# A change to a kernel

A Trainium2 kernel in raw Bass. Each change is traced through the code before it is run; then its result is given, and at the end why.

## The inputs

From the reference program:

~~~python
D_MODEL = 1024
BATCH = 1
SEQ = 256
DEPTH = 4
GRID_W = 64
CTX_LEN = 256
N_MIXERS = 3
EPS = 1e-6
NEG_INF = -1e30
ROPE_BASE = 10000.0
ADA_STD = 0.02
A_HEADS = 16
A_KV_HEADS = 4
A_HEAD_DIM = 64
A_WINDOW = 128
A_BLOCK = 128
A_WIDTH = A_HEADS * A_HEAD_DIM
A_KV_WIDTH = A_KV_HEADS * A_HEAD_DIM
A_IN = 2 * A_WIDTH + 2 * A_KV_WIDTH
B_HEADS = 8
B_NOPE = 128
B_ROPE = 64
B_VDIM = 128
B_Q_RANK = 256
B_KV_RANK = 128
B_BLOCK = 128
B_WIDTH = B_HEADS * B_VDIM
B_IN = B_Q_RANK + B_KV_RANK + B_ROPE + B_WIDTH
C_HEADS = 4
C_QK_DIM = 128
C_V_DIM = 256
C_QK_WIDTH = C_HEADS * C_QK_DIM
C_WIDTH = C_HEADS * C_V_DIM
C_CONV = 5
C_CHUNK = 128
C_IN = 2 * C_QK_WIDTH + 3 * C_WIDTH + 4 * C_HEADS
F_BIAS = 3.0
DEPTH_2 = 1
HEAD_DIM = 64
NSA_HEADS = 8
NSA_KV_GROUPS = 2
SWA_HEADS = 8
SWA_KV_GROUPS = 2
FOX_HEADS = 8
MIX_WIDTH = 8 * HEAD_DIM
N_BRANCH = 3
Q_BLOCK = 128
CMP_LEN = 32
CMP_STRIDE = 16
CMP_HIDDEN = 256
SLC_LEN = 64
SLC_TOPK = 8
NSA_WINDOW = 256
SWA_WINDOW = 128
def setup_inputs(seed=0):
    out = dict(first_inputs(seed))
    for name, value in second_inputs(seed + 1).items():
        if name != "x":
            out[name + "_2"] = value
    return out
def setup_inputs(seed=0):
    import zlib
    import numpy as np
    out = dict(_drawn_inputs(seed))
    spreads = {}
    factors = {'l0_sink': 8.0,
     'l1_g_qa': 3.462,
     'l3_sink': 8.0,
     'norm_mix_2': 3.319,
     'qk_gain_2': 5.247,
     'cmp_pos_2': 4.487,
     'sinks_2': 22.164,
     'conv_b_2': 6.197,
     'norm_ffn_2': 4.503}
    for name, (base, spread) in spreads.items():
        noise = np.random.default_rng([zlib.crc32(name.encode()), seed]).standard_normal(out[name].shape)
        drawn = base * np.exp(spread * noise) if base else spread * noise
        out[name] = jnp.asarray(drawn.astype(out[name].dtype))
    for name, factor in factors.items():
        out[name] = (out[name] * factor).astype(out[name].dtype)
    return out
~~~

## The kernel

This version passes the check below. Parts that the changes do not touch are left out, as marked.

~~~python
from contextlib import ExitStack
import numpy as np
import concourse.bass as bass
from concourse import mybir
F32 = mybir.dt.float32
ALU = mybir.AluOpType
ACT = mybir.ActivationFunctionType
AX_X = mybir.AxisListType.X
P = 128
D = 1024
DC = D // P
SEQ = 256
LT = SEQ // P
TILES = 2 * LT
HALF = 512
STRIP = 32
BLOCK = DC * HALF
RING = 3
# ... lines 19 to 23 left out
PADS = 6
# ... lines 25 to 29 left out
B_HEADS, B_NOPE, B_ROPE, B_V = 8, 128, 64, 128
B_QR, B_KVR = 256, 128
C_HEADS, C_QK, C_V, C_TAPS = 4, 128, 256, 5
HEADS2, DIM2 = 8, 64
# ... lines 34 to 39 stand in the diff
SC_PARTS = 8
HEADS_TURNED = (12, 14, 18)
P_ORDER = [(0, 0), (1, 0), (0, 1), (1, 1)] + [(b, t) for b in range(2, 7) for t in range(2)]
EARLY = 4
START_BANKS = [0, 1] + [4, 5, 6, 7, 2, 3, 0, 1]
TURNED_EARLY = 6
SWAPS = 4
# ... lines 47 to 49 left out
KINDS = ("window", "latent", "mlstm", "window")
NEXT = (1, 2, 3, "s")
MODULATION_STEPS = [("ada", _i, 8, 3 * _i) for _i in range(4)] + [("turn", 0, 0, 11)]
BESIDE = {0: [("z", 1, 4, 0), ("z", 2, 4, 2), ("z", 3, 4, 4), ("ada", 0, 8, 6), ("ada", 1, 8, 9), ("z", 4, 4, 10),
              ("z", 5, 4, 14), ("z", 6, 4, 16), ("ada", 2, 8, 18), ("z", 7, 4, 19), ("ada", 3, 8, 22), ("turn", 0, 0, 24)],
          1: MODULATION_STEPS, 2: MODULATION_STEPS, 3: [("z", _i, 4, 2 * _i - 2) for _i in range(1, 8)]}
# ... lines 56 to 59 left out
def weight_blocks():
    blocks = []
    blocks += [(f"0 ada {i}", BLOCK) for i in range(EARLY)]
    for layer, kind in enumerate(KINDS):
        if kind == "window":
            names = ("q0", "ada 4", "q1", "ada 5", "kv", "z0") if layer == 0 else ("q0", "q1", "kv", "z0")
            blocks += [(f"{layer} {n}", BLOCK) for n in names]
            blocks += [(f"{layer + (what == 'ada')} {what}{'' if what == 'z' else ' '}{i}", BLOCK) for what, i in BESIDE_BLOCKS[layer]]
        elif kind == "latent":
            blocks += [(f"{layer} down", BLOCK), (f"{layer} z0", BLOCK), (f"{layer} z1", BLOCK),
                       (f"{layer} uq", 2 * B_HEADS * (B_NOPE + B_ROPE)),
                       (f"{layer} ukv", B_HEADS * (B_NOPE + B_V))]
        else:
            blocks += [(f"{layer} v0", BLOCK), (f"{layer} gates", DC * 16)]
            blocks += [(f"{layer} {n}", BLOCK) for n in ("qk0", "qk1", "v1", "o0", "o1", "z0", "z1")]
        if kind != "window":
            blocks += [(f"{layer + 1} ada {i}", BLOCK) for i in range(EARLY)]
        if layer + 1 < len(KINDS):
            blocks += [(f"{layer} out0", BLOCK), (f"{layer + 1} ada 4", BLOCK), (f"{layer} out1", BLOCK), (f"{layer + 1} ada 5", BLOCK)]
        else:
            blocks += [(f"{layer} out0", BLOCK), (f"{layer} out1", BLOCK)]
    blocks += [(f"s p{i}", BLOCK) for i in range(6)] + [("s small", DC * 32), ("s p6", BLOCK)]
    blocks += [("s m0", BLOCK), ("s cmp_k", BLOCK), ("s cmp_v", BLOCK), ("s m1", BLOCK), ("s cmp_w2", 4 * DIM2)]
# ... lines 83 to 89 stand in the diff
WINDOW_QKV = {3: [("q", _c) for _c in range(8)] + [("k", 0), ("k", 1)] + [("v", _t) for _t in range(4)]}
WINDOW_QKV[0] = WINDOW_QKV[3][8:]
LATENT_Q = [entry for _c in range(4) for entry in (("rope", _c), ("nope", 2 * _c), ("nope", 2 * _c + 1))]
QK_TURNS = [(4, 5), (6, 7), (18,), (8, 9), (10, 11), (12, 13), (14, 15), (0, 1), (2, 3), (16, 17)]
# ... lines 94 to 123 left out
        last = layer == len(KINDS) - 1
# ... lines 125 to 173 left out
STAGES = {}
# ... lines 175 to 185 left out
BANK_OF, BEFORE, _holder, _last = [], [], {}, -1
# ... lines 187 to 197 left out
    elif _g in BESIDE_GROUPS:
# ... lines 199 to 204 left out
V_UPTO = [0]
# ... lines 206 to 225 left out
def build(nc, dram, out):
    with ExitStack() as ctx:
# ... lines 228 to 230 left out
        def flag(name):
            if name not in sems:
                sems[name] = ctx.enter_context(nc.semaphore(name.replace(" ", "_")))
            return sems[name]
        ring = sbuf("ring", [P, RING, BLOCK])
# ... lines 236 to 260 left out
        X, XN, HT, QT, KT, V, Z, R = (region(i) for i in range(8))
# ... lines 262 to 269 left out
        down = V[:, 0:4 * 384].rearrange("p (t n) -> p t n", t=TILES)
# ... lines 271 to 286 left out
        near = XN.rearrange("p (u n) -> p u n", n=P)
        decay_rows = [[probs[:, 0, 0:HALF], probs[:, 1, 0:HALF]], [probs[:, 2, 0:HALF], probs_t[:, 0, :]], [HT[:, 0:HALF], HT[:, HALF:2 * HALF]]]
        decay_turned = HT[:, 2 * HALF:4 * HALF].rearrange("p (s n) -> p s n", s=2)
        oT = feats(R)
        neg_top, floor = logf, gsum
        gate_logits, small_logits = probs_t[0:16, 1, :], probs_t[:, 1, 0:SEQ]
        hT2 = HT[:, 0:2048].rearrange("p (c t) -> p c t", c=DC)
        qk = region(3, 2)[:, 0:2 * 2432].rearrange("p (t n) -> p t n", t=LT)
        vv = KT[:, 768:768 + 2 * 1184].rearrange("p (t n) -> p t n", t=LT)
        qkT = region(5, 2)[:, 0:19 * SEQ].rearrange("p (c t) -> p c t", c=19)
        squares = [(X[:, 2048:4096], XN[:, 3200:3584]), (HT[:, 2048:4096], XN[:, 3584:3968])]
        branch_rows = Z[:, 768:768 + 2 * PAIRS * 260].rearrange("p (s n) -> p s n", s=2 * PAIRS)
        branch_turned = Z[:, 2328:2328 + PAIRS * HALF].rearrange("p (s n) -> p s n", s=PAIRS)
        o2T = QT[:, 0:3072].rearrange("p (c t) -> p c t", c=12)
        bias = R.rearrange("p (h j) -> p h j", h=16)
        rev_hot = XN[0:BUCKETS, 2048:2432]
        rev_mask = XN[0:16, 2432:2816]
        rev = XN[0:16, 2816:3200]
        merge = [[arena[:, 4096 * m + 2048 + D * t:4096 * m + 2048 + D * (t + 1)] for t in range(LT)]
                 for m in range(3)]
        merged = XN[:, 0:2048].rearrange("p (t n) -> p t n", t=LT)
        mergedT = hT2
        act = region(3, 2)[:, 0:FFC * SEQ].rearrange("p (c t) -> p c t", c=FFC)
# ... lines 310 to 315 stand in the diff
        hid = KT[:, 3136:3136 + 512].rearrange("p (w n) -> p w n", w=2)
        hidT = KT[:, 3648:3648 + 120].rearrange("p (w k n) -> p w k n", w=2, k=2)
        kc = KT[0:30, 3768:3832]
        vc = KT[0:N_CMP, 3832:3960].rearrange("p (g d) -> p g d", g=2)
        kcT = KT[:, 3960:3975]
# ... lines 321 to 325 left out
        negc_rows = [XN[64 * e:64 * e + 8, 0:2048].rearrange("p (r t) -> p r t", r=8) for e in range(2)]
        negcT = [probs_t[64 * e:64 * e + 8, 0, 0:SEQ] for e in range(2)]
        cst = lambda i: consts[:, P * i:P * (i + 1)]
        ident, turn, ones, upto, since = (cst(i) for i in range(5))
        cos, sin = consts[:, 6 * P:6 * P + SEQ], consts[:, 6 * P + SEQ:]
        vcol = lambda name: vec[:, VECTORS[name][0]:VECTORS[name][0] + VECTORS[name][1]]
# ... lines 332 to 338 stand in the diff
        far_scratch = nc.dram_tensor("far_scratch", (8, 8), F32, kind="Internal").ap()
        parts_made, parts_v, parts_a, sums_made = flag("parts_made"), flag("parts_v"), flag("parts_a"), flag("sums_made")
        made, saved_v, saved_a = flag("made"), flag("saved_by_vector"), flag("saved_by_scalar")
        weights_in = [flag(f"weights_in_{i}") for i in range(RING)]
# ... lines 343 to 355 left out
        def wait_saved(eng, stage, upto_group=None):
            groups = groups_of(stage)
            by_v, by_a = saved_counts(groups[-1 if upto_group is None else upto_group - 1] + 1)
# ... lines 359 to 364 left out
        def rows(t):
            return slice(t * P, (t + 1) * P)
        attention = {}
        window, first_pair, n_pairs = {}, {}, 0
        for layer in (0, 3):
            pairs = []
# ... lines 371 to 382 left out
        for t in range(TILES):
            lat = t < LT
            keys = slice(0, 2 * SEQ) if lat else slice(SEQ, 2 * SEQ)
            for h in range(B_HEADS):
                at, cols = slice(64 * (h % 2), 64 * (h % 2) + 64), slice(B_V * h, B_V * (h + 1))
# ... lines 388 to 395 left out
        for kind in ("sliding", "forget", "selected"):
            for t in (1, 0):
                n = P * (t + 1)
                for q in range(2):
                    for part in ("selected", "window") if kind == "selected" else (kind,):
                        i = ("selected", "window", "sliding", "forget").index(part)
                        values = []
                        for j in range(2):
# ... lines 404 to 409 left out
                            branch_pairs.append(dict(
                                part=part, t=t, n=n, heads=heads, queries=qc, keys=kc_at,
# ... lines 412 to 415 left out
                        branch_quads.append(dict(
                            part=part, t=t, first=part != "window", last=part != "selected",
# ... lines 418 to 498 left out
        def beside(layer):
            products, turns, tanhs, z_saves, ada_saves = {}, {}, {}, {}, {}
            for what, i, per_step, start in BESIDE[layer]:
# ... lines 502 to 509 left out
                elif i == EARLY - 1:
# ... lines 511 to 528 left out
                                   vcol(gain)[:, 4 * (i % 2) + j:4 * (i % 2) + j + 1], None) for j in range(4)]
        def turned_qk(i, ps):
            gain_of = lambda c: half_gain[:, 8 + c // 4:9 + c // 4] if c < 12 else \
                vcol("gain")[:, (5 if c < 16 else 1 if c < 18 else 3):][:, 0:1]
# ... lines 533 to 538 stand in the diff
        def _(pe):
            mm = nc.tensor.matmul
            def begin(g):
                assert g == groups_begun[0], (g, groups_begun, GROUP_STAGE[g])
                groups_begun[0] += 1
                return free_bank(g)
            def free_bank(g):
# ... lines 546 to 551 left out
                return bank[BANK_OF[g]]
            def weights(name):
                i = BLOCK_AT[name]
                pe.wait_ge(weights_in[i % RING], 16 * (i // RING + 1))
                return ring[:, i % RING, :]
            def project(g, pairs, out=None, stop_inc=True):
                ps = begin(g)
                dst = ps[0:pairs[0][0].shape[1], 0:pairs[0][1].shape[1]]
                for k, (a, b) in enumerate(pairs):
                    last = mm(dst, a, b, start=(k == 0), stop=(k == len(pairs) - 1))
# ... lines 562 to 585 left out
            def modulation_products(layer, i, done=True):
                which, blocks = modulation_of(i)
# ... lines 588 to 593 left out
                for k in range(DC):
                    if (layer, i) == (0, 0) and k % (DC // 2) == 0:
                        pe.wait_ge(flag("first_half_in") if k == 0 else weights_in[0], 16)
# ... lines 597 to 607 left out
            def modulation_turn(layer, which):
                g, n = modulation_group(layer, "turn" if which == "early" else "late turn"), 2 * EARLY if which == "early" else 4
                pe.wait_ge(saved_v, V_UPTO[modulation_group(layer, which) + 1])
# ... lines 611 to 671 left out
            def cumulated():
# ... lines 673 to 676 left out
                mm(ps[:, 8:16], upto, logf[:, 1, :], start=False, stop=True).then_inc(made, 1)
# ... lines 678 to 727 left out
            def branch_products(i):
                m, half, t = branch_of[i]
                pe.wait_ge(b_saved, 8 * (BRANCH_ORDER.index(m) + 1))
# ... lines 731 to 872 left out
            def attend_window(layer):
                pairs, p0 = window[layer], first_pair[layer]
# ... lines 875 to 892 left out
                def outputs(k):
# ... lines 894 to 898 left out
                    dst = o_bank[(k0 + k) % 2]
# ... lines 900 to 967 left out
            def seven_products(layer, b, between=None):
                at, g = FIRST_QUAD[layer] + b, STAGES[f"{layer} quads"][b]
                w = weights(f"{layer} {QUADS[layer][b]}").rearrange("p (k n) -> p k n", k=DC)
                t1, t2, t4 = weight_sums[layer][b]
                s1, s2, s3, s4 = token_sums[layer]
                by_feature = QUADS[layer][b][0] == "q"
                def product(i, tokens, columns):
                    for j in range(2):
                        for k in range(4):
                            if at == 0 and i < 2 and j == 0:
                                wait_saved(pe, "0 hT", 4 * i + k + 1)
                            left, right = (columns, tokens) if by_feature else (tokens, columns)
# ... lines 980 to 984 left out
                product(0, part_of(hT, 0, 0), part_of(w, 0, 0)).then_inc(parts_made, 1)
                product(1, part_of(hT, 0, 1), part_of(w, 0, 1)).then_inc(parts_made, 1)
# ... lines 987 to 993 left out
                product(2, s2, t2).then_inc(parts_made, 1)
                if b:
                    pe.wait_ge(saved_v, V_UPTO[STAGES[f"{layer} quads"][b - 1] + 1])
                product(3, s1, t1).then_inc(parts_made, 1)
                pe.wait_ge(parts_a, at + 1)
                pe.wait_ge(sums_made, 4 * at + 3)
                product(4, s3, part_of(w, 1, 0)).then_inc(parts_made, 1)
                pe.wait_ge(parts_v, 6 * at + 1)
                product(5, s4, part_of(w, 1, 1)).then_inc(parts_made, 1)
# ... lines 1003 to 1005 left out
                product(6, part_of(hT, 1, 1), t4).then_inc(made, 1)
                weights_done()
            def output_projection(layer, tiles):
                groups, src = y_groups(layer), oT if KINDS[layer] == "mlstm" else qT
# ... lines 1010 to 1052 left out
            for layer, kind in enumerate(KINDS):
# ... lines 1054 to 1086 left out
                elif kind == "latent":
# ... lines 1088 to 1110 left out
                    groups = list(groups_of(f"{layer} v"))
# ... lines 1112 to 1118 left out
                else:
# ... lines 1120 to 1131 left out
                    pe.wait_ge(saved_v, V_UPTO[g + 1])
# ... lines 1133 to 1142 left out
                    groups = list(groups_of(f"{layer} z"))
# ... lines 1144 to 1157 left out
            groups = groups_of("s p")
            for at, (i, t) in enumerate(P_ORDER):
# ... lines 1160 to 1166 left out
                if (i, t) == (6, 0):
                    wait_saved(pe, "s p", 12)
                    pe.wait_ge(saved_v, V_UPTO[STAGES["s small logits"][0] + 1])
# ... lines 1170 to 1195 left out
            groups = groups_of("s out")
            for t in range(LT):
                wait_tile("s yT", t)
                for half in range(2):
                    token_major([groups[2 * t + half]], f"s out{half}", mergedT, [t])
# ... lines 1201 to 1207 left out
            def gated_products(f, ps, cols, parts=range(2)):
                w = weights(f"s ff{f // 2}")
                for part in parts:
                    for k in range(DC):
                        a = k * HALF + SEQ * part + P * (f % 2)
                        last = mm(ps[:, SEQ * part + cols.start:SEQ * part + cols.stop], w[:, a:a + P], hT2[:, k, cols],
                                  start=(k == 0), stop=(k == DC - 1))
                return last
            groups = groups_of("s ff")
            wait_tile("s h2T", 0)
            gated_products(0, free_bank(groups[0]), rows(0))
            gated_products(1, free_bank(groups[1]), rows(0), (0,))
            turn_tile("s h2T", 1, 4 * 4 + LT)
            gated_products(1, bank[BANK_OF[groups[1]]], rows(0), (1,))
            wait_tile("s h2T", 1)
            for f, g in enumerate(groups):
# ... lines 1224 to 1247 stand in the diff
            steps = flag("vector_step")
            taken = [0]
            def step(ins):
                taken[0] += 1
                return ins.then_inc(steps, 1)
            def settle():
                dve.wait_ge(steps, taken[0])
            def wait_made(g):
                dve.wait_ge(made, g + 1)
                return bank[BANK_OF[g]]
            def save(stage, outputs, part=None):
                for i, g in enumerate(groups_of(stage)):
                    if not owner(g, "v") or (part is not None and i not in part):
                        continue
                    ps = wait_made(g)
                    for dst, src, by, plus in outputs(i, ps):
                        if by is None:
                            last = vec_op.tensor_copy(dst, src)
                        elif plus is None:
                            last = vec_op.tensor_scalar(dst, src, by, None, ALU.mult)
                        else:
                            last = vec_op.tensor_scalar(dst, src, by, plus, ALU.mult, ALU.add)
# ... lines 1270 to 1281 left out
            def beside_step(layer, i):
                z_saves, ada_saves = beside(layer)[3:5]
                if i in z_saves:
                    gate_feature_values(layer, LT if layer == 3 else TILES, z_saves[i])
                    dve.wait_ge(saved_v, V_UPTO[z_group(layer, z_saves[i]) + 1])
                if i in ada_saves:
                    save_modulation(layer + 1, ada_saves[i])
            def scale_columns(layer):
                dve.wait_ge(saved_v, V_UPTO[modulation_group(layer, "turn") + 1])
# ... lines 1291 to 1294 left out
            def scale_gates(layer):
                dve.wait_ge(saved_v, V_UPTO[modulation_group(layer, "late turn") + 1])
# ... lines 1297 to 1321 left out
            def rotate(a, b):
                for i in range(a, b):
                    dst, other = swaps[i][2], swapped[:, i % SWAPS, :]
# ... lines 1325 to 1328 left out
                    vec_op.tensor_tensor(dst, dst, other, ALU.add).then_inc(flag("rotated"), 1)
# ... lines 1330 to 1340 left out
            def attend_window(layer):
                pairs, p0 = window[layer], first_pair[layer]
# ... lines 1343 to 1420 left out
            def save_cumulated_turn():
# ... lines 1422 to 1425 left out
                dve.wait_ge(saved_v, V_UPTO[g + 1])
# ... lines 1427 to 1450 left out
            def compressed_maxima():
                dve.wait_ge(saved_v, V_UPTO[STAGES["s sc"][0] + 1])
# ... lines 1453 to 1458 left out
                for t in (1, 0):
                    vec_op.tensor_tensor(cscore[:, t], cscore[:, t], cstat[:, t, 0, :].unsqueeze(2).broadcast_to([P, HEADS2, N_CMP]),
                                         ALU.subtract).then_inc(flag("cshift_ready"), 1)
# ... lines 1462 to 1480 left out
            def save_branch(i):
                (m, half, t), g = branch_of[i], STAGES["s branch"][i]
                cols = slice(HALF * half, HALF * (half + 1))
# ... lines 1484 to 1486 left out
                dst = merged[:, t, cols] if m == BRANCH_ORDER[0] else branch_tmp
                vec_op.scalar_tensor_tensor(dst, merge[m][t][:, cols], 1.0, ps[:, :], ALU.add, ALU.mult).then_inc(saved_v, 1)
                if m != BRANCH_ORDER[0]:
                    dve.wait_ge(saved_v, V_UPTO[g + 1])
# ... lines 1491 to 1556 left out
            def finish_log_forget(rows_of, target, value):
                dve.wait_ge(flag("softplus"), value)
                dve.wait_ge(flag("forget_ready"), value)
                vec_op.tensor_tensor(target, target, rows_of, ALU.subtract).then_inc(flag("logf_ready"), 1)
            def add_tokens(layer):
                wait_saved(dve, f"{layer} hT")
                s1, s2, s3, s4 = token_sums[layer]
# ... lines 1564 to 1568 left out
                vec_op.tensor_tensor(s4, part_of(hT, 0, 1), s2, ALU.subtract).then_inc(flag("token_sums_ready"), 1)
            def combine(layer, b, between):
# ... lines 1571 to 1573 left out
                def add(dst, i, term, have):
                    dve.wait_ge(parts_v, 6 * at + have)
                    return vec_op.scalar_tensor_tensor(dst, pair_of(part_bank(layer, b, i)[:, :]), scale, term, ALU.mult, ALU.add)
                if b:
                    dve.wait_ge(saved_v, V_UPTO[STAGES[f"{layer} quads"][b - 1] + 1])
# ... lines 1579 to 1598 left out
            def mlstm(layer):
# ... lines 1600 to 1605 left out
                dve.wait_ge(saved_v, V_UPTO[g + 1])
# ... lines 1607 to 1611 left out
                vec_op.memset(Z[:, 0:PADS * 520], 0.0).then_inc(flag("pad_cleared"), 1)
# ... lines 1613 to 1615 left out
                def convolve(c, taps):
                    w = lambda j: vcol("conv")[:, C_TAPS * c + j:C_TAPS * c + j + 1]
                    pad, dst = qk_pad[:, c % PADS], qT[:, c, :].rearrange("p (s t) -> p s t", s=2)
                    for j in taps:
                        if j == 0:
                            dve.wait_ge(parts_v, 6 * (FIRST_QUAD[layer] + c // 4) + 6)
                            dve.wait_ge(saved_v, V_UPTO[STAGES[f"{layer} quads"][c // 4] + 1])
# ... lines 1623 to 1672 left out
                dve.wait_ge(saved_v, V_UPTO[g + 1])
# ... lines 1674 to 1707 left out
                def products(i):
# ... lines 1709 to 1711 left out
                    for d in range(2):
                        row, cols = decay_rows[i % 3][d], q["used"][d]
# ... lines 1714 to 1725 left out
                def both_directions(i):
                    q, s = decay[i], 2 * i % SLOTS
                    d = 1 - q["base"]
                    base, other, cols = decay_rows[i % 3][q["base"]], decay_rows[i % 3][d], q["used"][d]
# ... lines 1730 to 1732 left out
                def save_output(i):
                    q = decay[i]
                    cols = slice(C_V * q["h"], C_V * (q["h"] + 1))
# ... lines 1736 to 1738 left out
                def normalise_head(j):
                    t, h = j // C_HEADS, j % C_HEADS
                    dve.wait_ge(flag("roots_done"), root_at[f"{layer} head {j}"])
                    cols = slice(C_V * h, C_V * (h + 1))
                    vec_op.scalar_tensor_tensor(o[:, t, cols], o[:, t, cols], rstd[:, 16 + 4 * t + h:17 + 4 * t + h],
                                                z[:, t, cols], ALU.mult, ALU.mult).then_inc(flag("heads_normed"), 1)
# ... lines 1745 to 1766 left out
            def residual(layer, tiles):
                groups = y_groups(layer)
                def gated(i):
                    half, t = i // tiles, i % tiles
                    ps = wait_made(groups[i])
                    dve.wait_ge(flag("y_squared"), y_before[layer] + i + 1)
                    cols = slice(HALF * half, HALF * (half + 1))
                    vec_op.tensor_tensor(y[:, t, cols], ps[:, :], gate_rows[:, t // LT, cols], ALU.mult).then_inc(saved_v, 1)
# ... lines 1775 to 1779 left out
                for t in range(tiles):
# ... lines 1781 to 1784 left out
                    dve.wait_ge(saved_v, V_UPTO[groups[tiles + t] + 1])
# ... lines 1786 to 1806 left out
            for layer, kind in enumerate(KINDS):
# ... lines 1808 to 1849 left out
                elif kind == "latent":
# ... lines 1851 to 1853 left out
                    wait_saved(dve, f"{layer} down")
# ... lines 1855 to 1858 left out
                    def open_gate(b, i):
                        k = 4 * b + i
                        dst = quad_target(layer, b, *((0, 0), (1, 1), (0, 1), (1, 0))[i])
                        dve.wait_ge(flag("z_tanh"), z_before[layer] + k + 1)
                        dve.wait_ge(parts_v, 6 * (FIRST_QUAD[layer] + b) + min(6, (1, 5, 6, 7)[i]))
                        if i == 3:
                            dve.wait_ge(saved_v, V_UPTO[STAGES[f"{layer} quads"][b] + 1])
# ... lines 1866 to 1920 left out
            dve.wait_ge(saved_v, V_UPTO[STAGES["s small"][0] + 1])
# ... lines 1922 to 1948 left out
            for i, g in enumerate(groups_of("s out")):
                t, half = i // 2, i % 2
                cols = slice(HALF * half, HALF * (half + 1))
                ps = wait_made(g)
                vec_op.tensor_tensor(x[:, t, cols], x[:, t, cols], ps[:, :], ALU.add).then_inc(saved_v, 1)
# ... lines 1954 to 1961 left out
            for f, g in enumerate(groups_of("s ff")):
                ps = wait_made(g)
                w = lambda j: vcol("ff_conv")[:, 3 * f + j:3 * f + j + 1]
                dst = ff_pre[:, f % 2, :]
                step(vec_op.tensor_scalar(dst, ps[:, 0:SEQ], w(2), vcol("ff_bias")[:, f:f + 1], ALU.mult, ALU.add))
                settle()
                step(vec_op.scalar_tensor_tensor(dst[:, 1:SEQ], ps[:, 0:SEQ - 1], w(1), dst[:, 1:SEQ], ALU.mult, ALU.add))
                settle()
                vec_op.scalar_tensor_tensor(dst[:, 2:SEQ], ps[:, 0:SEQ - 2], w(0), dst[:, 2:SEQ], ALU.mult, ALU.add)\
# ... lines 1971 to 1981 stand in the diff
            def wait_made(g):
                sc.wait_ge(made, g + 1)
                return bank[BANK_OF[g]]
            def save(stage, outputs, part=None):
                for i, g in enumerate(groups_of(stage)):
                    if not owner(g, "a") or (part is not None and i not in part):
                        continue
                    ps = wait_made(g)
                    for dst, src, by, plus in outputs(i, ps):
                        if by is None:
                            last = act_op(dst, src, ACT.Copy)
                        else:
                            last = act_op(dst, src, ACT.Identity, bias=0.0 if plus is None else plus, scale=by)
# ... lines 1995 to 2023 left out
            def attend_window(layer):
                pairs, p0 = window[layer], first_pair[layer]
# ... lines 2026 to 2069 left out
            def attend_branches():
# ... lines 2071 to 2078 left out
                def save_turned(i):
# ... lines 2080 to 2083 left out
                    act_op(branch_turned[:, i % PAIRS, 0:w], turned_bank[i % 2][:, 0:w], ACT.Copy).then_inc(b_tsaved, 1)
# ... lines 2085 to 2100 left out
            def save_hidden(w):
                ps = wait_made(STAGES["s hid"][w])
                act_op(hid[:, w, :], ps[:, 0:CMP_HID], ACT.Copy).then_inc(saved_a, 1)
# ... lines 2104 to 2140 left out
            def save_first_part(layer, b):
                at = FIRST_QUAD[layer] + b
                sc.wait_ge(parts_made, 6 * at + 1)
                act_op(first_part, part_bank(layer, b, 0)[:, :], ACT.Copy, scale=QUAD_SCALE[layer]).then_inc(parts_a, 1)
            def mlstm(layer):
# ... lines 2146 to 2150 left out
                def save_v(t):
                    ps = wait_made(groups_of(f"{layer} v")[t])
                    act_op(v[:, t, 0:HALF], ps[:, :], ACT.Copy).then_inc(saved_a, 1)
# ... lines 2154 to 2191 left out
                def save_turned(i):
# ... lines 2193 to 2196 left out
                    act_op(decay_turned[:, i % 2, 0:w], turned_bank[i % 2][:, 0:w], ACT.Copy).then_inc(d_tsaved, 1)
# ... lines 2198 to 2241 left out
            for layer, kind in enumerate(KINDS):
# ... lines 2243 to 2263 left out
                elif kind == "latent":
                    for t, g in enumerate(groups_of(f"{layer} down")):
# ... lines 2266 to 2270 left out
                        act_op(down[:, t, :], ps[:, 0:384], ACT.Copy).then_inc(saved_a, 1)
# ... lines 2272 to 2306 left out
            for k in range(2):
                act_op(shifted[0:64, 1, k, :], ps[64 * k:64 * k + 64, 0:SEQ], ACT.Copy)
                last = act_op(shifted[64:128, 1, k, 0:SEQ - 1], ps[64 * k:64 * k + 64, 1:SEQ], ACT.Copy)
# ... lines 2310 to 2319 left out
            for t in range(LT):
                sc.wait_ge(saved_v, V_UPTO[STAGES["s out"][2 * t + 1] + 1])
                square_x(t)
                if t == 0:
                    save("s h2T", turned_pair("norm_ffn"), range(0, 2))
            save("s h2T", turned_pair("norm_ffn"), range(2, 4))
            for f in range(FFC):
                sc.wait_ge(flag("ff_pre_ready"), f + 1)
# ... lines 2328 to 2333 stand in the diff
            taken = [0]
            def step(ins):
                taken[0] += 1
                ins.then_inc(steps, 1)
                pool.wait_ge(steps, taken[0])
# ... lines 2339 to 2354 left out
            def weight_differences(layer, b):
                at, block = FIRST_QUAD[layer] + b, BLOCK_AT[f"{layer} {QUADS[layer][b]}"]
                w = ring[:, block % RING, :].rearrange("p (k n) -> p k n", k=DC)
                t1, t2, t4 = weight_sums[layer][b]
                pool.wait_ge(weights_in[block % RING], 16 * (block // RING + 1))
                if b:
                    pool.wait_ge(parts_made, 6 * at - 2)
                nc.gpsimd.tensor_tensor(t1, part_of(w, 1, 0), part_of(w, 0, 0), ALU.subtract).then_inc(sums_made, 1)
                pool.wait_ge(sums_made, 4 * at + 1)
                nc.gpsimd.tensor_tensor(t2, part_of(w, 1, 1), t1, ALU.subtract).then_inc(sums_made, 1)
                nc.gpsimd.tensor_tensor(part_of(w, 1, 0), part_of(w, 1, 1), part_of(w, 1, 0), ALU.subtract).then_inc(sums_made, 1)
            def last_difference(layer, b):
                at, block = FIRST_QUAD[layer] + b, BLOCK_AT[f"{layer} {QUADS[layer][b]}"]
                w = ring[:, block % RING, :].rearrange("p (k n) -> p k n", k=DC)
                t1, t2, t4 = weight_sums[layer][b]
# ... lines 2370 to 2372 left out
                nc.gpsimd.tensor_tensor(t4, part_of(w, 0, 1), t2, ALU.subtract).then_inc(sums_made, 1)
# ... lines 2374 to 2382 left out
            def gates_out(layer):
                pool.wait_ge(saved_v, V_UPTO[STAGES[f"{layer} gate"][0] + 1])
# ... lines 2385 to 2465 left out
            pool.wait_ge(saved_v, V_UPTO[STAGES["s rev"][0] + 1])
# ... lines 2467 to 2472 left out
            for i, q in enumerate(branch_pairs):
# ... lines 2474 to 2477 left out
                for e in range(2):
                    row, s = branch_rows[:, 2 * (i % PAIRS) + e, 0:q["n"]], 2 * i % SLOTS + e
                    if q["gates"][e] is None:
                        nc.gpsimd.tensor_scalar(row, row, stat[:, 3, s:s + 1], None, ALU.mult).then_inc(b_norm, 1)
                    else:
# ... lines 2483 to 2488 stand in the diff
            for i, (_, used) in enumerate(BLOCKS):
                if i >= RING:
                    if i - RING < len(block_free_at):
                        used_by, value = block_free_at[i - RING]
                        sp.wait_ge(used_by, value)
                    else:
                        sp.wait_ge(flag("down_used"), i - RING - len(block_free_at) + 1)
                if i == 0:
                    sp.dma_start(ring[:, 0, 0:used // 2], dram["stream"][0, :, 0:used // 2]).then_inc(flag("first_half_in"), 16)
                a = 0 if i else used // 2
                sp.dma_start(ring[:, i % RING, a:used], dram["stream"][i, :, a:used])\
                  .then_inc(weights_in[i % RING], 16)
                if i == 0:
                    sp.dma_start(consts[:, :], dram["consts"]).then_inc(flag("constants_in"), 16)
                    sp.dma_start(vec[:, :], dram["vectors"]).then_inc(flag("constants_in"), 16)
                if i == 0:
                    sp.dma_start(x[:, 0:LT, :], dram["x"].rearrange("(t p) d -> p t d", p=P)).then_inc(flag("x_in"), 16)
                    sp.dma_start(x[:, LT:TILES, :], dram["ctx"].rearrange("(t p) d -> p t d", p=P)).then_inc(flag("x_in"), 16)
# ... lines 2507 to 2517 stand in the diff
def spread(v):
    return np.broadcast_to(np.asarray(v).reshape(1, -1), (P, np.asarray(v).size))
def block_of(w):
    k, n = w.shape
    return w.reshape(k // P, P, n).transpose(1, 0, 2).reshape(P, -1)
def lay_out_weights(w):
    out = {}
    for layer, kind in enumerate(KINDS):
# ... lines 2526 to 2531 left out
        if kind == "window":
            q = w_in[:, :1024].reshape(D, A_HEADS, A_DIM)[:, Q_ORDER, :].reshape(D, 1024)
# ... lines 2534 to 2536 left out
        elif kind == "latent":
            kpe = w_in[:, 384:448]
            out[f"{layer} down"] = block_of(np.concatenate([w_in[:, :384], kpe, kpe], axis=1))
# ... lines 2540 to 2551 left out
    at, cols = 0, {}
# ... lines 2553 to 2555 left out
        cols[n] = w_in[:, at:at + k]
# ... lines 2557 to 2571 left out
    gate, up, down = (np.asarray(w[n])[0] for n in ("w_gate_2", "w_up_2", "w_down_2"))
    for i in range(FFC // 2):
        at = slice(2 * P * i, 2 * P * (i + 1))
# ... lines 2575 to 2661 left out
~~~

## The check

Each version is built for the chip and then run in the instruction-level simulator with its race detector on. The run must end, and the outputs must be finite and agree with the reference within bounds. A version can fail by a data race, a semaphore race, a deadlock, NaN or inf, wrong values, a read of memory that it has not written, or a refusal by the build. The simulator fills memory that was never written with NaN and refuses most reads of bytes that still belong to an earlier tile.

## Change 1, to the kernel above

~~~diff
--- before.py
+++ after.py
@@ -34,6 +34,9 @@
 N_CMP, CMP_LEN, CMP_STRIDE, CMP_HID = 15, 32, 16, 256
 FF = 2816
 FFC = FF // P
+DOWN_BLOCKS = (FFC + 3) // 4
+DOWN_PAIRS = [list(range(2 * _i, min(2 * _i + 2, FFC // 2))) for _i in range(DOWN_BLOCKS)]
+DOWN_ORDER, LAST_ORDER = (0, 1, 5, 2, 3, 4, 6), (0, 1, 2, 3, 5, 4, 6)
 BUCKETS = 32
 BRANCH_ORDER = (1, 2, 0)
 BEFORE_BRANCHES = 5
@@ -83,7 +86,7 @@
     blocks += [(f"s m{i}", BLOCK) for i in range(2, 6)]
     blocks += [(f"s branch{i}", BLOCK) for i in BRANCH_ORDER] + [("s out0", BLOCK), ("s out1", BLOCK)]
     blocks += [(f"s ff{i}", BLOCK) for i in range(FFC // 2)]
-    blocks += [(f"s down{i}", D * min(4, FFC - 4 * i)) for i in range((FFC + 3) // 4)]
+    blocks += [(f"s down{i}", D * min(4, FFC - 4 * i)) for i in range(DOWN_BLOCKS)]
     return blocks
 BLOCKS = weight_blocks()
 BLOCK_AT = {name: i for i, (name, _) in enumerate(BLOCKS)}
@@ -310,6 +313,11 @@
         ff_pre = V[:, 0:2 * SEQ].rearrange("p (b t) -> p b t", b=2)
         ff_act = V[:, 512:512 + 2 * SEQ].rearrange("p (b t) -> p b t", b=2)
         branch_tmp = V[:, 1024:1024 + HALF]
+        act_parts = act[:, :, :].rearrange("p (a k) (t n) -> p a k t n", k=2, t=2)
+        act_sums = [r.rearrange("p (a n) -> p a n", n=P) for r in
+                    (XN[:, 0:1408], XN[:, 1408:2816], KT[:, 1536:2944], HT[:, 2048:3456])]
+        down_sums = [[r[:, 1024 * i:1024 * (i + 1)].rearrange("p (a n) -> p a n", n=HALF) for i in range(3)] for r in (Z, R)]
+        down_first, down_total, down_other = (V[:, 1536 + HALF * i:1536 + HALF * (i + 1)] for i in range(3))
         spare = gate_rows.rearrange("p r d -> p (r d)")
         shifted = spare[:, 0:1024].rearrange("p (w g t) -> p w g t", w=2, g=2)
         windows = spare[:, 1024:2048].rearrange("p (w c s) -> p w c s", w=2, c=16)
@@ -332,7 +340,8 @@
         bank = [ctx.enter_context(nc.psum_tensor(f"bank{i}", [P, HALF], F32)) for i in range(8)]
         score_bank, turned_bank = [bank[4], bank[5]], [bank[3], bank[6]]
         o_bank = [bank[2], bank[7]]
-        ff_banks = [bank[4], bank[5], bank[6], bank[7]]
+        ff_banks = [bank[i] for i in (4, 5, 7, BANK_OF[STAGES["s ff"][FFC - 4]], BANK_OF[STAGES["s ff"][FFC - 3]], 6,
+                                      BANK_OF[STAGES["s ff"][FFC - 2]])]
         scratch = nc.dram_tensor("rev_scratch", (P, 16, 384), F32, kind="Internal").ap()
         g_scratch = nc.dram_tensor("g_scratch", (8, HALF), F32, kind="Internal").ap()
         gate_scratch = nc.dram_tensor("gate_scratch", (2, DC, P), F32, kind="Internal").ap()
@@ -533,6 +542,9 @@
             return [(qkT[:, c, :], ps[:, SEQ * j:SEQ * (j + 1)], gain_of(c), None) for j, c in enumerate(QK_TURNS[i])]
         def turned_merged(i, ps):
             return [(mergedT[:, 4 * (i % 2):4 * (i % 2) + 4, rows(i // 2)], ps[:, :].rearrange("p (c t) -> p c t", c=4), 0.5, None)]
+        def down_block(i):
+            n = len(DOWN_PAIRS[i])
+            return ring[:, BLOCK_AT[f"s down{i}"] % RING, 0:2 * D * n].rearrange("p (a k h n) -> p a k h n", a=n, k=2, h=2)
         block = ctx.enter_context(nc.Block())
         block_free_at, groups_begun, modulations = [], [0], []
         @block.tensor
@@ -1224,24 +1236,43 @@
                 gated_products(f, begin(g), rows(1) if f < 2 else slice(0, SEQ)).then_inc(made, 1)
                 if f % 2:
                     weights_done()
-            late = FFC - FFC % 4
-            for f in range(late):
-                w = weights(f"s down{f // 4}")
-                pe.wait_ge(saved_v, V_UPTO[groups[f] + 1])
-                for t in range(LT):
-                    for half in range(2):
-                        a = D * (f % 4) + HALF * half
-                        last = mm(ff_banks[2 * t + half][:, :], act[:, f, rows(t)], w[:, a:a + HALF], start=(f == 0), stop=False)
-                if f % 4 == 3:
-                    last.then_inc(flag("down_used"), 1)
-            w = weights(f"s down{late // 4}")
-            for t in range(LT):
-                for half in range(2):
-                    for f in range(late, FFC):
-                        pe.wait_ge(saved_v, V_UPTO[groups[f] + 1])
-                        a = D * (f % 4) + HALF * half
-                        last = mm(ff_banks[2 * t + half][:, :], act[:, f, rows(t)], w[:, a:a + HALF], start=False, stop=(f == FFC - 1))
-                    last.then_inc(flag("sum_made"), 1)
+            def down_products(i, product, pairs):
+                w = down_block(i)
+                s1, s2, s3, s4 = act_sums
+                t1, t2, t4 = down_sums[i % 2]
+                for a in pairs:
+                    b = a - DOWN_PAIRS[i][0]
+                    left, right = ((act_parts[:, a, 0, 0, :], w[:, b, 0, 0, :]), (act_parts[:, a, 1, 0, :], w[:, b, 1, 0, :]),
+                                   (s2[:, a, :], t2[:, b, :]), (s1[:, a, :], t1[:, b, :]), (s3[:, a, :], w[:, b, 0, 1, :]),
+                                   (s4[:, a, :], w[:, b, 1, 1, :]), (act_parts[:, a, 1, 1, :], t4[:, b, :]))[product]
+                    last = mm(ff_banks[product][:, :], left, right, start=(a == 0), stop=(a == FFC // 2 - 1))
+                return last
+            def down_ready(i, product):
+                if product == 2:
+                    pe.wait_ge(flag("down_sums"), 3 * i + 2)
+                elif product == 3:
+                    pe.wait_ge(saved_v, V_UPTO[groups[FFC - 2] + 1])
+                    pe.wait_ge(flag("down_sums"), 3 * i + 1)
+                elif product == 4:
+                    pe.wait_ge(flag("down_differences"), i + 1)
+                elif product == 6:
+                    pe.wait_ge(flag("down_sums"), 3 * i + 3)
+                if 2 <= product <= 5:
+                    pe.wait_ge(flag("act_sums"), i + 1)
+            for i in range(DOWN_BLOCKS - 2):
+                weights(f"s down{i}")
+                pe.wait_ge(saved_v, V_UPTO[groups[4 * i + 3] + 1])
+                for product in DOWN_ORDER:
+                    down_ready(i, product)
+                    last = down_products(i, product, DOWN_PAIRS[i])
+                last.then_inc(flag("down_used"), 1)
+            pe.wait_ge(saved_v, V_UPTO[groups[FFC - 1] + 1])
+            for product in LAST_ORDER:
+                for i in range(DOWN_BLOCKS - 2, DOWN_BLOCKS):
+                    weights(f"s down{i}")
+                    down_ready(i, product)
+                    last = down_products(i, product, DOWN_PAIRS[i])
+                last.then_inc(flag("sum_made"), 1)
         @block.vector
         def _(dve):
             vec_op = nc.vector
@@ -1971,11 +2002,50 @@
                     .then_inc(flag("ff_pre_ready"), 1)
                 dve.wait_ge(flag("ff_gelu"), f + 1)
                 vec_op.tensor_tensor(act[:, f, :], ps[:, SEQ:2 * SEQ], ff_act[:, f % 2, :], ALU.mult).then_inc(saved_v, 1)
-            for t in range(LT):
-                for half in range(2):
-                    cols = slice(HALF * half, HALF * (half + 1))
-                    dve.wait_ge(flag("sum_made"), 2 * t + half + 1)
-                    vec_op.tensor_tensor(x[:, t, cols], x[:, t, cols], ff_banks[2 * t + half][:, :], ALU.add).then_inc(flag("out_ready"), 1)
+            for i in range(DOWN_BLOCKS):
+                n, w = len(DOWN_PAIRS[i]), down_block(i)
+                t1, t2, t4 = (r[:, 0:n, :] for r in down_sums[i % 2])
+                at = BLOCK_AT[f"s down{i}"]
+                dve.wait_ge(weights_in[at % RING], 16 * (at // RING + 1))
+                if i >= 2:
+                    dve.wait_ge(flag("down_used"), i - 1)
+                vec_op.tensor_tensor(t1, w[:, :, 0, 1, :], w[:, :, 0, 0, :], ALU.subtract).then_inc(flag("down_sums"), 1)
+                dve.wait_ge(flag("down_sums"), 3 * i + 1)
+                vec_op.tensor_tensor(t2, w[:, :, 1, 1, :], t1, ALU.subtract).then_inc(flag("down_sums"), 1)
+                dve.wait_ge(flag("down_sums"), 3 * i + 2)
+                vec_op.tensor_tensor(t4, w[:, :, 1, 0, :], t2, ALU.subtract).then_inc(flag("down_sums"), 1)
+            out_of = lambda t, half: x[:, t, HALF * half:HALF * (half + 1)]
+            def add_part(dst, i, term):
+                return vec_op.tensor_tensor(dst, term, ff_banks[i][:, :], ALU.add)
+            def add(dst, term):
+                return vec_op.tensor_tensor(dst, dst, term, ALU.add)
+            def part_made(i):
+                dve.wait_ge(flag("sum_made"), LAST_ORDER.index(i) + 1)
+            part_made(0)
+            add_part(out_of(0, 0), 0, out_of(0, 0)).then_inc(flag("first_part_added"), 1)
+            dve.wait_ge(flag("first_part_added"), 1)
+            part_made(1)
+            add_part(out_of(0, 0), 1, out_of(0, 0)).then_inc(flag("out_ready"), 1)
+            part_made(2)
+            dve.wait_ge(flag("first_down_saved"), 1)
+            step(add_part(down_total, 2, down_first))
+            settle()
+            step(add(out_of(0, 1), down_total))
+            part_made(3)
+            settle()
+            step(add_part(out_of(0, 1), 3, out_of(0, 1)))
+            step(add_part(out_of(1, 1), 3, out_of(1, 1)))
+            settle()
+            part_made(5)
+            add_part(out_of(0, 1), 5, out_of(0, 1)).then_inc(flag("out_ready"), 1)
+            part_made(4)
+            step(add_part(down_other, 4, down_total))
+            settle()
+            add(out_of(1, 1), down_other).then_inc(flag("out_ready"), 1)
+            step(add(out_of(1, 0), down_other))
+            settle()
+            part_made(6)
+            add_part(out_of(1, 0), 6, out_of(1, 0)).then_inc(flag("out_ready"), 1)
         @block.scalar
         def _(sc):
             act_op = nc.scalar.activation
@@ -2328,6 +2398,8 @@
                 if f >= 2:
                     sc.wait_ge(saved_v, V_UPTO[STAGES["s ff"][f - 2] + 1])
                 act_op(ff_act[:, f % 2, :], ff_pre[:, f % 2, :], ACT.Gelu_apprx_tanh).then_inc(flag("ff_gelu"), 1)
+            sc.wait_ge(flag("first_part_added"), 1)
+            act_op(down_first, ff_banks[0][:, :], ACT.Copy).then_inc(flag("first_down_saved"), 1)
         @block.gpsimd
         def _(pool):
             steps = flag("gpsimd_step")
@@ -2483,6 +2555,24 @@
                         nc.gpsimd.tensor_scalar(row, row, stat[:, 3, s:s + 1], q["gates"][e], ALU.mult, ALU.mult).then_inc(b_norm, 1)
             for t in range(LT):
                 root_of_x(f"s ffn {t}")
+            def add_acts(i):
+                a, b = DOWN_PAIRS[i][0], DOWN_PAIRS[i][-1] + 1
+                s1, s2, s3, s4 = (r[:, a:b, :] for r in act_sums)
+                part = lambda k, t: act_parts[:, a:b, k, t, :]
+                pool.wait_ge(saved_v, V_UPTO[STAGES["s ff"][2 * b - 1] + 1])
+                nc.gpsimd.tensor_tensor(s3, part(0, 0), part(0, 1), ALU.subtract)
+                step(nc.gpsimd.tensor_tensor(s1, part(0, 1), part(1, 1), ALU.add))
+                step(nc.gpsimd.tensor_tensor(s2, s1, part(0, 0), ALU.subtract))
+                nc.gpsimd.tensor_tensor(s4, part(1, 0), s2, ALU.subtract).then_inc(flag("act_sums"), 1)
+            def subtract_down(i):
+                at, w = BLOCK_AT[f"s down{i}"], down_block(i)
+                pool.wait_ge(weights_in[at % RING], 16 * (at // RING + 1))
+                pool.wait_ge(flag("down_sums"), 3 * i + 1)
+                nc.gpsimd.tensor_tensor(w[:, :, 0, 1, :], w[:, :, 1, 1, :], w[:, :, 0, 1, :], ALU.subtract).then_inc(flag("down_differences"), 1)
+            for i in range(DOWN_BLOCKS):
+                add_acts(i)
+            for i in range(DOWN_BLOCKS):
+                subtract_down(i)
         @block.sync
         def _(sp):
             sp.dma_start(cond[:, :, :], dram["cond"]).then_inc(flag("cond_in"), 16)
@@ -2507,11 +2597,10 @@
                 if i == BLOCK_AT["0 q0"]:
                     sp.dma_start(masks[:, :, :].rearrange("p s k -> p (s k)"), dram["masks"][0]).then_inc(flag("first_masks_in"), 16)
                     sp.dma_start(table[:, :], dram["table"]).then_inc(flag("table_in"), 16)
-            for t in range(LT):
-                for half in range(2):
-                    cols = slice(HALF * half, HALF * (half + 1))
-                    sp.wait_ge(flag("out_ready"), 2 * t + half + 1)
-                    sp.dma_start(out[0, rows(t), cols], x[:, t, cols]).then_inc(flag("out_written"), 16)
+            for i, (t, half) in enumerate(((0, 0), (0, 1), (1, 1), (1, 0))):
+                cols = slice(HALF * half, HALF * (half + 1))
+                sp.wait_ge(flag("out_ready"), i + 1)
+                sp.dma_start(out[0, rows(t), cols], x[:, t, cols]).then_inc(flag("out_written"), 16)
             sp.wait_ge(flag("out_written"), 16 * 2 * LT)
 def columns_of(v):
     return np.asarray(v).reshape(-1, P).T
~~~

### Trace

1. The hunks, in order.
- Constants: FFC=22, DOWN_BLOCKS=6, DOWN_PAIRS=[0,1],[2,3],[4,5],[6,7],[8,9],[10]; two product orders.
- `weight_blocks`: same six down blocks.
- New views: `act_parts` (11,2,2,128); `act_sums` in XN, XN, KT, HT; `down_sums` in Z, R; `down_first/total/other` at V[1536:3072].
- `ff_banks`: 4, 5, 7, bank of ff18, bank of ff19, 6, bank of ff20.
- `down_block(i)`: ring slot viewed as (a,k,h,n).
- PE: seven products per pair; waits `down_sums`, `down_differences`, `act_sums`, `saved_v`; increments `down_used`, `sum_made`.
- DVE: t1, t2, t4 per block, then the combination into x.
- ACT: copy of `ff_banks[0]` to `down_first`.
- Pool: `add_acts`, then `subtract_down` in place in the ring.
- SP: output order (0,0),(0,1),(1,1),(1,0).

2. Algebra. Write Atk for token tile t, chunk k, and Bkh for the weights. P0=A00B00, P1=A01B10, s1=A10+A11, s2=s1−A00, s3=A00−A10, s4=A01−s2, t1=B01−B00, t2=B11−t1, t4=B10−t2. P2=s2t2, P3=s1t1, P4=s3(B11−B01), P5=s4B11, P6=A11t4. Winograd has S1=A10+A11, S3=A00−A10, U2=P0+P2, C00=P0+P1, C01=U2+P3+P5, U3=U2+P4, C11=U3+P3, C10=U3−A11(t2−B10)=U3+P6. The DVE code adds exactly these: out(0,1) gets total, P3, P5; out(1,1) gets P3 and `down_other`; out(1,0) gets `down_other` and P6. `part(k, t)` gives `part(0,1)`=A10 and `part(1,0)`=A01, as required. The arithmetic is exact.

3. Space overlap. Regions are 4096 wide (`merge` uses `4096 * m`). `act` is region(3,2)[0:5632], so QT whole and KT[0:1536]; s3 at KT[1536:2944] starts just past it. s4 at HT[2048:3456] is past `hT2` (0:2048). s1 and s2 overwrite `merged` and `rev*` in XN. Pool writes them only after `saved_v` for ff3, which follows PE's "s out" and ff matmuls. `down_sums` takes Z[0:3072] and R[0:3072], written by DVE after its ff loop; the latest old users (`qkT`, `branch_rows`, `branch_turned`, `bias`) belong to the attention before "s out". V[1536:3072] is clear of `ff_pre`, `ff_act` and `branch_tmp`. Where `square_x` puts its scrap output is left out.

4. Ring and `down_used`. PE increments it for i=0..3, four in all. SP's else branch needs i−3−len(`block_free_at`)+1. With ff10 the last entry, down0..2 wait on ff8..ff10 blocks being done, and down3, 4, 5 wait `down_used` ≥1, 2, 3. DVE at i=2..5 waits `down_used` ≥1..4: i=5 reuses R, last read by PE block 3, the fourth increment. Can slot reuse overtake DVE or Pool readers? `down_used` i+1 rides on product 6, after PE's waits `down_sums` ≥3i+3 and `down_differences` ≥i+1, so every reader of block i has completed. The Trainium skill's TensorE page states that matmuls complete in program order, so the last increment covers the earlier ones.

5. Is there a cycle? Pool runs all six `add_acts`, which need only `saved_v` up to ff21; DVE gives those inside its ff loop. DVE i=0 needs down0 only; i=2 needs `down_used` 1, needing `down_differences` 1, needing `down_sums` 1 and the finished `add_acts`. DVE i=3 needs down3, which SP loads after `down_used` 1. In the last stage, product 0 waits for down4 and down5 (`down_used` 2, 3, already given). Product 2 needs `down_sums` 14 and 17, which DVE gives after `down_used` 3 and 4. Every wait is reachable.

6. In-place weight difference. Pool overwrites `w[:, :, 0, 1, :]` after `down_sums` ≥3i+1, which is the only DVE read of that part (t1). PE reads it in product 4 only, after `down_differences` ≥i+1. Pool's read of `w[:, :, 1, 1, :]` meets only other reads. Ordered.

7. Pool's `s3` write has no increment. `act_sums` comes on the s4 instruction, after two `step` waits. The Trainium skill's GPSIMD page warns that consecutive Pool instructions are no barrier across cores, but each core handles its own partitions in order and an instruction completes only when all eight finish. All four operands span the same partitions, so s1's completion follows s3's share. s2 and s4 read after explicit waits. This closes with modest doubt.

8. PSUM banks, PE side. Product 3 (bank of ff18) waits `saved_v` through ff20, and the later products 4 (ff19) and 6 (ff20) inherit it. Block 0 products 0, 1, 5, 2 write banks 4, 5, 6, 7 after the `saved_v` wait for ff3. The passing code wrote the same four banks after its wait for ff f, so either the late ff groups avoid 4–7 or the old code had the same exposure; the `BANK_OF` lines are left out. If ff cycles banks 0–3, ff18, 19, 20 hold three distinct banks and ff21 the fourth, which is unused, matching the choice. `start=(a == 0)` opens each bank once and each product owns a whole bank.

9. PSUM readers. ACT reads bank 4 after `first_part_added`, so it never overlaps DVE's first read. DVE's next PSUM reads are banks 5, then 7 after `first_down_saved`. No two engines share a bank. Each `add_part` has one PSUM input. `part_made` values: 0→1, 1→2, 2→3, 3→4, 5→5, 4→6, 6→7, matching `LAST_ORDER`.

10. DVE same-engine hazards. t1→t2→t4 are separated by `down_sums` waits. out(0,0): waited by `first_part_added`. `down_total` settles before use; out(0,1) settles between its three writes; `down_other` settles; out(1,1)'s second write follows a settle; out(1,0) settles before P6. `out_ready` order (0,0),(0,1),(1,1),(1,0) matches SP. DVE rewrites t1 at i+2 after its own reads at block i; `down_used` i+1 covers them through `down_sums`.

11. Semaphores. `down_sums`, `out_ready`, `act_sums`, `down_differences`, `sum_made` and `down_used` each have one incrementing engine in order. `weights_in` waits for down3..5 cannot be overshot, as no later block follows before slot release; for down0..2 the next DMA waits `down_used`, which follows these waits. Five semaphores are added; the total cannot be formed.

12. Activation reads. PE block i reads chunks up to 4i+3 after `saved_v` for that group; the last stage waits ff21. `add_acts(i)` waits ff(2b−1): 3, 7, …, 21. n=1 for block 5 gives 2048 elements, equal to its `used`.

13. Weighing. No certain fault was found. The riskiest new accesses are the PE writes into the banks of ff18–ff20, closed by `pe.wait_ge(saved_v, V_UPTO[groups[FFC - 2] + 1])`, and the in-place Pool write, closed by the `down_sums` and `down_differences` waits. The remaining doubt is a race through the unseen bank assignment or the unsignalled s3 write; fp32 Winograd rounding is small. The version is expected to pass.

Verdict before the run: it passes the check (chance of passing: 77 in 100).

### Result

The version passed the check.

## Why change 1 passed

A near version failed with a data race:

~~~text
PsumBankConflict: PSUM bank conflict (core 0): Activation READ(bank4) and the earlier DVE READ(bank4) both use PSUM bank 4, partitions 0-31, and nothing orders them: the earlier instruction is DVE instruction #1562 and engine Activation is only synchronized with DVE instructions through #1555.
Prior Instruction I-8354 : DVE TensorTensor wait:S[sum_made]>=1 out=[dt.float32@arena_set:[[32768, 128], [1, 512]]] in=[dt.float32@arena_set:[[32768, 128], [1, 512]], dt.float32@bank4_set:[[512, 128], [1, 512]]] op=AluOpType.add  update:S[vector_step]++1
[cut]
~~~

From that version to this one:

~~~diff
--- before.py
+++ after.py
@@ -2023,6 +2023,6 @@
                 dve.wait_ge(flag("sum_made"), LAST_ORDER.index(i) + 1)
             part_made(0)
-            step(add_part(out_of(0, 0), 0, out_of(0, 0)))
-            settle()
+            add_part(out_of(0, 0), 0, out_of(0, 0)).then_inc(flag("first_part_added"), 1)
+            dve.wait_ge(flag("first_part_added"), 1)
             part_made(1)
             add_part(out_of(0, 0), 1, out_of(0, 0)).then_inc(flag("out_ready"), 1)
@@ -2399,5 +2399,5 @@
                     sc.wait_ge(saved_v, V_UPTO[STAGES["s ff"][f - 2] + 1])
                 act_op(ff_act[:, f % 2, :], ff_pre[:, f % 2, :], ACT.Gelu_apprx_tanh).then_inc(flag("ff_gelu"), 1)
-            sc.wait_ge(flag("sum_made"), 1)
+            sc.wait_ge(flag("first_part_added"), 1)
             act_op(down_first, ff_banks[0][:, :], ACT.Copy).then_inc(flag("first_down_saved"), 1)
         @block.gpsimd
~~~

The most exposed place is the first product, P0 in `ff_banks[0]` (bank 4), because two engines read it. VectorE adds it into `out_of(0, 0)`, and ScalarE copies it into `down_first` for the Winograd sums.

In the near version ScalarE waited on `sc.wait_ge(flag("sum_made"), 1)`, the same value VectorE's `part_made(0)` waits for. Both engines were released by the same matmul, and VectorE's read incremented only `vector_step`, which no printed ScalarE line waits on. The message names that pair: "Activation READ(bank4) and the earlier DVE READ(bank4)", with I-8354 waiting `sum_made>=1` and updating `vector_step`.

The passing version attaches `.then_inc(flag("first_part_added"), 1)` to that read, and ScalarE runs `sc.wait_ge(flag("first_part_added"), 1)` before its copy. The copy therefore starts after VectorE's read has completed, and through it after `sum_made` 1. VectorE's own wait on the flag replaces `settle()` before the second write of `out_of(0, 0)`. VectorE does not read bank 4 again.

The rule comes from the message and from the Trainium skill's page "PSUM — Partial Sum Buffer": two engines on one bank and quadrant at once collide, reads against reads included, and colliding readers mostly get wrong data. The two sources agree. No run on the chip is shown.

The trace in hindsight. Step 9 decided it: "ACT reads bank 4 after `first_part_added`, so it never overlaps DVE's first read".

Step 11 counts the new semaphores rightly: `down_sums`, `down_differences`, `act_sums`, `first_part_added` and `first_down_saved` are five. Its list of flags with one incrementing engine leaves out the last two; each of those has one as well.

Step 9 is false as worded in "No two engines share a bank": VectorE and ScalarE both read bank 4, and what holds is that they do not read it at once. Step 3 is too wide in saying that `s1` and `s2` overwrite `rev*`: they cover `rev_hot` and `rev_mask` but end at column 2816 of XN, where `rev` begins. Neither slip changes the verdict.

Step 8 rested on the left-out `BANK_OF` lines, step 4 on the left-out `weights_done` and `block_free_at`, step 3 on the left-out `square_x`. The pass settles these and the unsignalled `s3` write of step 7 for the simulator only. Step 13 named other accesses as riskiest than bank 4.

To carry over. When a change makes two engines read the same PSUM bank and quadrant, as when one matmul result feeds both a VectorE add and a ScalarE copy, check that one read is ordered after the other, for instance by a wait on an increment attached to the other reader's instruction. A wait by both on the matmul's semaphore leaves the two reads unordered.
